# One trunk layer: delta-rule, sparse attention, pooling mixers, then squared-ReLU feed-forward

A Trainium2 kernel in Tile, and a series of changes to it. Each change is traced through the code, then its result is given.

The kernel splits fp32 operands into high and low F32R parts, and `mm3` sums three products per operand pair in PSUM. `side_by_side` advances several Python generators by weighted cost, so their instructions are traced interleaved. In the late part these are `attentions`, `out_gdn` and `out_begin`, which opens five groups of the last output pass before the last attention head is ready. A final loop finishes those groups, adds them into `x2`, normalises each token tile and transposes it into `h2h` and `h2l` for the blocked feed-forward. Tile orders all work by tile dependencies and slots, with 27 slots for tag "t" and one tag per PSUM bank, and `kp` keeps chosen instructions in program order.

## The inputs

The reference program's inputs, by name, type and shape:

~~~text
x: float32 [1, 512, 1024]
norm_mix: float32 [1, 1024]
w_in: float32 [1, 1024, 2974]
conv_w: float32 [1, 4, 1152]
a_log: float32 [1, 6]
dt_bias: float32 [1, 6]
gdn_norm: float32 [1, 64]
nsa_q_norm: float32 [1, 64]
nsa_k_norm: float32 [1, 3, 64]
cmp_pos: float32 [1, 2, 32, 64]
cmp_w1: float32 [1, 2, 2048, 256]
cmp_w2: float32 [1, 2, 256, 64]
pool_w: float32 [1, 4, 64, 64]
pool_scale: float32 [1, 256]
w_out: float32 [1, 1024, 1024]
norm_ffn: float32 [1, 1024]
w_ffn1: float32 [1, 1024, 4096]
w_ffn2: float32 [1, 4096, 1024]
~~~

## The kernel

This version passes the check below. Parts that the changes do not touch are left out, as marked.

~~~python
from contextlib import ExitStack
import concourse.bass as bass
import concourse.tile as tile
from concourse import mybir
from concourse.bass import ts
from concourse.masks import make_identity
from concourse._compat import with_exitstack
F32 = mybir.dt.float32
F32R = mybir.dt.float32r
BF16 = mybir.dt.bfloat16
F16 = mybir.dt.float16
U16 = mybir.dt.uint16
I32 = mybir.dt.int32
AF = mybir.ActivationFunctionType
ALU = mybir.AluOpType
AX = mybir.AxisListType
PSUM = bass.MemoryType.PSUM
P = 128
T = 512
D = 1024
NT = T // P
KC = D // P
DFF = 4096
H = 6
HD = 64
NEG = -1e30
EPS = 1e-6
def f32v(ap):
    return ap.bitcast(F32)
@with_exitstack
def trunk_kernel(ctx, tc, x, norm_mix, w_in, conv_w, a_log, dt_bias, gdn_norm, nsa_q_norm, nsa_k_norm,
                 cmp_pos, cmp_w1, cmp_w2, pool_w, pool_scale, w_out, norm_ffn, w_ffn1, w_ffn2, out):
    nc = tc.nc
    V, S, G, PE, SY = nc.vector, nc.scalar, nc.gpsimd, nc.tensor, nc.sync
    def pool(name, bufs, side="left", space=None, reuse="tile"):
        kw = {} if space is None else {"space": space}
        return tc.tile_pool(name=name, bufs=bufs, side=side, reuse_waits=reuse, **kw)
# ... lines 38 to 41 left out
    def nm(s):
        _n[0] += 1
        return f"{s}{_n[0]}"
    def banks(*ids):
        c = [0]
        def get():
            b_ = ids[c[0] % len(ids)]
            c[0] += 1
            return bank.tile([P, 512], F32, tag=f"b{b_}", name=nm("ps"))
        return get
# ... lines 52 to 55 left out
    def ctile(shape, dt, name):
        return cst.tile(shape, dt, tag=name, name=name)
    r2 = ctx.enter_context(pool("r2", 1))
    N2 = 27
    def t2(shape, name, dt=F32):
        return r2.tile(shape, dt, tag="t", name=nm(name), bufs=N2)
# ... lines 62 to 72 left out
    def bc(ap, name, n, tmp=True):
        t = xin.tile([P, n], F32, tag=name, name=name) if tmp else ctile([P, n], F32, name)
        SY.dma_start(t, ap.partition_broadcast(P))
        return t
    def rsqrt(y, a, n, p=P):
        V.tensor_single_scalar(y.bitcast(I32), a.bitcast(I32), 1, ALU.logical_shift_right)
        V.tensor_scalar(y.bitcast(I32), y.bitcast(I32), -1.0, float(0x5EF759DF - 0x80000000), ALU.mult, ALU.add)
        t = sml.tile([P, n], F32, tag=f"rs{n}", name=nm("rs"))[:p]
        for _ in range(3):
            if n == 1:
                V.scalar_tensor_tensor(t, y, a, y, ALU.mult, ALU.mult)
            else:
                V.tensor_tensor(t, y, y, ALU.mult)
                V.tensor_tensor(t, t, a, ALU.mult)
            V.scalar_tensor_tensor(y, t, -1.5, y, ALU.add, ALU.mult)
    late = []
    def load(parts, pl_=None, tag="", bufs=(1, 1, 4)):
# ... lines 90 to 92 left out
        hi, lo = (pl_.tile([P, nk, n], F32R, tag=t_ + tag, name=nm(t_), bufs=bufs[1]) for t_ in ("hi", "lo"))
        rs = []
        for k in range(0, nk, bufs[2]):
            r = pl_.tile([P, bufs[2], n], F32, tag="raw" + tag, name=nm("raw"), bufs=bufs[0])
# ... lines 97 to 101 left out
    def split(rs, hi, lo, e="AG"):
        for r, k in rs:
            {"A": S.copy, "V": V.tensor_copy, "G": G.tensor_copy}[e[0]](hi[:, k], r)
            {"V": V, "G": G}[e[1]].tensor_tensor(lo[:, k], r, f32v(hi[:, k]), ALU.subtract)
        return hi, lo
    def load_half(parts, tag="", bufs=(2, 2, 2), e="AG"):
        return split(*load(parts, tag=tag, bufs=bufs), e)
    def mm3(ps, ah, al, bh, bl, start, stop, **kw):
        PE.matmul(ps, ah, bh, start=start, stop=False, **kw)
        PE.matmul(ps, ah, bl, start=False, stop=False, **kw)
        PE.matmul(ps, al, bh, start=False, stop=stop, **kw)
    def split_rows(dst_h, dst_l, ps):
        S.copy(dst_h, ps)
        V.tensor_tensor(dst_l, ps, f32v(dst_h), ALU.subtract)
    kp = tc.keep_in_program_order
    def norm_sq(i):
        ss = sml.tile([P, 1], F32, tag="ss0", name=nm("ss"))
        sq = xin.tile([P, D], F32, tag="sq", name=nm("sq"))
        kp(S.activation(sq, xw[i], AF.Square, accum_out=ss))
        nr[i] = ss
    def norm_root(i):
        ss = nr[i]
        r, t = (sml.tile([P, 1], F32, tag=t_, name=nm(t_)) for t_ in ("r1", "rs1"))
# ... lines 125 to 135 left out
    def norm_b(i):
        scr = [t2([P, T], "scr") for _ in range(2)]
        for b in range(2):
            kp(V.scalar_tensor_tensor(scr[b], xt[i][b], nr[i][0], gmix[b], ALU.mult, ALU.mult))
        nps[i] = [pg() for _ in range(2)]
        for ps, sc in zip(nps[i], scr):
            for k in range(4):
                t_ = kp(PE.transpose(ps[:, ts(k, P)], sc[:, ts(k, P)], ident))
        return t_
    def norm_c(i):
        for q, ps in enumerate(nps[i]):
            c = slice(4 * q, 4 * q + 4), ts(i, P)
            p3 = ps.rearrange("p (k t) -> p k t", k=4)
            a_ = kp(S.copy(hTh[:, c[0], c[1]], p3))
            v_ = kp(V.tensor_tensor(hTl[:, c[0], c[1]], p3, f32v(hTh[:, c[0], c[1]]), ALU.subtract))
        return a_, v_
    hTh = hTp.tile([P, KC, T], F32R, tag="hTh", name="hTh")
    hTl = hTp.tile([P, KC, T], F32R, tag="hTl", name="hTl")
    win = w_in[0]
    slab_a = ([], [])
    def load_x(i):
        t = xin.tile([P, D], F32, tag=f"x{i}", name=f"x{i}")
        SY.dma_start(t, x[0, ts(i, P), :])
        xw[i] = t
        xt[i] = [t[:, ts(b, T)] for b in range(2)]
    def dma_a(q):
        rows = slice(512 * q, 512 * q + 512)
        return load([(0, win[rows, 1536:1804]), (268, win[rows, 2700:2718])], xin, f"a{q}")
    def hi_a(q):
        rs, hi, lo = ra[q]
        for r, k in rs:
            kp(S.copy(hi[:, k], r))
    def lo_a(q):
        rs, hi, lo = ra[q]
        for r, k in rs:
            kp(V.tensor_tensor(lo[:, k], r, f32v(hi[:, k]), ALU.subtract))
        for k in range(4):
            for c, t_ in enumerate((hi, lo)):
                slab_a[c].append(t_[:, k])
    xt, xw, ra, nr, nps = {}, {}, [], {}, {}
    onep = xin.tile([P, P], F32, tag="onep", name="onep")
    V.memset(onep, 1.0)
    one1 = xin.tile([1, 1], F32, tag="one1", name="one1")
# ... lines 179 to 190 left out
    BA = ctile([P, NT, 12], F32, "BA")
    gate = ctile([P, NT, 18], F32, "gate")
    aps = {}
    def proj_a(i, k0, k1):
        if k0 == 0:
            aps[i] = pm()
        ps = aps[i][:, :286]
        for k in range(k0, k1):
            ah, al = hTh[:, k, ts(i, P)], hTl[:, k, ts(i, P)]
            kp(PE.matmul(ps, ah, slab_a[0][k], start=k == 0, stop=False))
            kp(PE.matmul(ps, ah, slab_a[1][k], start=False, stop=False))
            kp(PE.matmul(ps, al, slab_a[0][k], start=False, stop=k == KC - 1))
    def block_mask(name, cond_pattern):
        t = ctile([P, P], F32, name)
        G.memset(t, 1.0)
        step, base, mult = cond_pattern
        G.affine_select(t, t, [[step, P]], ALU.is_ge, 0.0, base=base, channel_multiplier=mult)
        G.memset(t[0:64, 64:128], 0.0)
        G.memset(t[64:128, 0:64], 0.0)
        return t
# ... lines 211 to 215 left out
    lvf = xin.tile([P, 7, 64], F32, tag="lvf", name="lvf")
# ... lines 217 to 227 left out
    negf = xin.tile([P, P], F32, tag="negf", name="negf")
# ... lines 229 to 236 left out
    ngc = xin.tile([P, NT, 32], F32, tag="ngc", name="ngc")
# ... lines 238 to 274 left out
    vrow = xin.tile([78, P], F32, tag="vrow", name="vrow")
# ... lines 276 to 314 left out
    yTh, yTl = [None] * KC, [None] * KC
    def y_tiles(cs):
        for c in cs:
            yTh[c], yTl[c] = t2([P, T], f"yTh{c}", F32R), t2([P, T], f"yTl{c}", F32R)
# ... lines 319 to 322 left out
    VC = ctile([96, 2, 2, HD], F32R, "VC")
    KCT = ctile([P, 2, 64], F32R, "KCT")
    kr = gdp.tile([P, NT, H, HD], F32, tag="kr", name="kr")
    qr = gdp.tile([P, NT, H, HD], F32, tag="qr", name="qr")
    vb = gdp.tile([P, NT, H, HD], F32, tag="vb", name="vb")
    zt = gdp.tile([P, NT, H, HD], F32, tag="zt", name="zt")
    def heads(ap, n):
        return ap.rearrange("p (h d) -> p h d", h=n)
# ... lines 331 to 339 left out
    def chunks(parts):
        for q in range(2):
            nsl[0] += 1
            hi, lo = load_half([(c0, v[4 * P * q:4 * P * q + 4 * P]) for c0, v in parts], e="AV")
            yield [(4 * q + k, hi[:, k], lo[:, k]) for k in range(4)]
    def proj_tok(parts, done):
        pss = [pm() for _ in range(2)]
        for ws in chunks(parts):
            for b, ps in enumerate(pss):
                for k, wh, wl in ws:
                    for i in range(2):
                        for n_, (a_, w_) in enumerate(((hTh, wh), (hTh, wl), (hTl, wh))):
                            PE.matmul(ps[:, ts(i, 256)], a_[:, k, ts(2 * b + i, P)], w_,
                                      start=(k == 0 and n_ == 0 and i == 0),
                                      stop=(k == KC - 1 and n_ == 2 and i == 1), skip_group_check=True)
                    yield 0.64
        done([ps.rearrange("p (i n) -> p i n", i=2) for ps in pss])
    def proj_feat(cols, done):
        pss = [pm() for _ in cols]
        for ws in chunks([(P * f, win[:, c:c + P]) for f, c in enumerate(cols)]
                         if len(cols) == 1 or cols[1] != cols[0] + P else [(0, win[:, cols[0]:cols[0] + 2 * P])]):
            for f, ps in enumerate(pss):
                for k, wh, wl in ws:
                    mm3(ps, wh[:, ts(f, P)], wl[:, ts(f, P)], hTh[:, k], hTl[:, k], k == 0, k == KC - 1)
                    yield 0.64
        yield from done(pss)
    Fs = {}
    def windows(pss):
        for a, ps in enumerate(pss):
            for kv in range(2):
                F = t2([P, 528], f"F{a}{kv}")
                G.memset(F[:, 504:528], 0.0)
                src = ps[64 * kv:64 * kv + 64]
                S.copy(F[0:64, 0:512], src)
                S.copy(F[64:128, 0:511], src[:, 1:512])
                Fs[a, kv] = F
        yield 0
# ... lines 377 to 425 left out
    def unit_norm(kind):
        ss, dst = (ssk, kr) if kind == "k" else (ssq, qr)
        V.tensor_scalar(ss, ss, 0.5, 0.5 * EPS, ALU.mult, ALU.add)
        rs = ctile([P, NT, H], F32, f"rs{kind}")
        rsqrt(rs.rearrange("p i h -> p (i h)"), ss.rearrange("p i h -> p (i h)"), 24)
        if kind == "k":
            V.tensor_tensor(rs, rs, sbt, ALU.mult)
        else:
            V.tensor_scalar(rs, rs, 0.125, None, ALU.mult)
        for i in range(NT):
            V.tensor_tensor(dst[:, i], dst[:, i], rs[:, i].unsqueeze(2).to_broadcast([P, H, HD]), ALU.mult)
    def prep_heads(src, kg, qn, dst):
        n = len(dst)
        X = [t2([P, 4, P], "X") for _ in range(NT)]
        for b in range(2):
            scr = t2([P, 2, 4, HD], "qks")
            s_ = scr[:, :, 0:n]
            ss = sml.tile([P, 2, n], F32, tag=f"ssp{n}", name=nm("ss"))
            r = sml.tile([P, 2, n], F32, tag=f"rp{n}", name=nm("r"))
# ... lines 445 to 488 left out
    def compress_half(a, q):
# ... lines 490 to 502 left out
        w2 = cmp_.tile([P, 2, HD], F32, tag="w2", name=nm("w2"))
        S.dma_start(w2, cmp_w2[0, a].rearrange("(m p) d -> p m d", p=P))
        hid = cmp_.tile([P, 256], F32, tag="hid", name=nm("hid"))
# ... lines 506 to 509 left out
        hh = cmp_.tile([P, 128], F32, tag="hh", name=nm("hh"))
        ht = cmp_.tile([P, 128], F32, tag="ht", name=nm("ht"))
# ... lines 512 to 514 left out
        if a == 0:
# ... lines 516 to 518 left out
            kcs = cmp_.tile([64, HD], F32, tag="kcs", name=nm("kcs"))
            ss = sml.tile([P, 1], F32, tag="ss1", name=nm("ss"))
            r = sml.tile([P, 1], F32, tag="r1", name=nm("r"))
# ... lines 522 to 525 left out
            kx = cmp_.tile([64, 2, P], F32, tag="hid", name=nm("kx"))
# ... lines 527 to 542 left out
    PW = ctile([P, 2, P], F32, "PW")
# ... lines 544 to 547 left out
    def pooling(f, ps):
        A = t2([P, 528], "pA")
        M = t2([P, T], "pM")
# ... lines 551 to 570 left out
        S.activation(yTh[6 + f], pp, AF.Copy, scale=sc)
        V.scalar_tensor_tensor(yTl[6 + f], pp, sc, f32v(yTh[6 + f]), ALU.mult, ALU.subtract)
    def gate_z(c0, ps, src):
        for b in range(2):
            n = src[b].shape[-1]
            t = t2([P, 2, 256], "zs")[:, :, :n]
            S.activation(t, src[b], AF.Tanh, scale=0.5)
            zo = zt[:, 2 * b:2 * b + 2].rearrange("p i h d -> p i (h d)")[:, :, c0:c0 + n]
            V.scalar_tensor_tensor(zo, t, 1.0, src[b], ALU.add, ALU.mult)
            for i in range(2 * b, 2 * b + 2):
                z3 = zt[:, i, c0 // HD:(c0 + n) // HD, :]
                G.tensor_tensor(z3, z3, gnh.unsqueeze(1).to_broadcast([P, n // HD, HD]), ALU.mult)
    def vcopy(b0, pss):
        for i in range(NT):
            src = pss[i // 2][:, i % 2, 0:128].rearrange("p (k d) -> p k d", k=2)
            if i not in Vt:
                Vt[i] = t2([P, 4, HD], "Vt") if i == 2 else t2([P, 4, 2, HD], "Vt", F32R)
            if i == 2:
                S.copy(Vt[i][:, b0:b0 + 2], src)
            else:
                split_rows(Vt[i][:, b0:b0 + 2, 0], Vt[i][:, b0:b0 + 2, 1], src)
    def conv_slab(cols):
        fs = {"q": 0, "k": 384, "v": 768, "u": 2718}
        def done(pss):
            for (kind, j), ps in zip(cols, pss):
                if kind == "u":
                    pooling(j, ps)
                else:
                    conv(kind, j, ps)
                    if kind != "v" and j == 2:
                        unit_norm(kind)
                yield 0.5
        yield from proj_feat([fs[k] + P * j for k, j in cols], done)
# ... lines 604 to 606 left out
    GB = dict(kT=2, D1=2, LT=4, QK=4, qdT=4, tmp=3, gls=2, vn=2, S=3, L16=4)
    for a in range(2):
        GB.update({f"X{a}": 1, f"IX{a}": 1, f"TT1{a}": 1, f"T{a}": 4, f"R{a}": 2})
    def bch(r):
        return r.unsqueeze(2).to_broadcast([P, H, HD])
    def bs(m):
        return m.unsqueeze(1).to_broadcast([P, 6, 64])
    def w1t(shape, name, tag=None, dt=F32):
        tag = tag or name
        pl_ = gs if tag in ("LT", "QK", "qdT", "gls", "vn", "S", "tmp") else gt
        return pl_.tile(shape, dt, tag=tag, name=nm(name), bufs=GB[tag])
    def hcol(s_):
        return 2 * (s_ % 3) + s_ // 3
    def v6(ps):
        return ps[:, 0:384].rearrange("p (s c) -> p s c", s=6)
    def head_T(src):
        ps = pp_()
        for j in range(3):
            PE.transpose(ps[:, ts(j, P)], src[:, 2 * j:2 * j + 2, :].rearrange("p a d -> p (a d)"), ident)
        return ps[:, 0:384].rearrange("p (j a t) -> p j a t", j=3, a=2)
    def decayed(dst, kT, qT, dec):
        for hp in range(2):
            kk = pp_()
            for j in range(3):
                for p in range(2):
                    PE.matmul(kk[halves[p], ts(j, 64)], kT[halves[hp], j, p], qT[halves[hp], j, p], start=True, stop=True)
            yield 0.3
            ss = slice(3 * hp, 3 * hp + 3)
            V.tensor_tensor(dst[:, ss], kk[:, 0:192].rearrange("p (s c) -> p s c", s=3), dec[:, ss], ALU.mult)
    def gdn_prep_k(i):
# ... lines 637 to 641 left out
        de = pp_()
        PE.matmul(de[:, 0:384], sgt, gU.rearrange("p a j c -> p (a j c)"), start=True, stop=False, skip_group_check=True)
        PE.matmul(de[:, 0:384], identb, bs(nm64), start=False, stop=True, skip_group_check=True)
        yield 0.9
        D1, LT = w1t([P, 6, 64], "D1"), w1t([P, 6, 64], "LT")
# ... lines 647 to 653 left out
        L16 = w1t([P, 6, 64], "L16", "L16", F16)
        V.tensor_scalar(L16, LT, -1.0, None, ALU.mult)
        grp[i] = dict(kT=kT, D1=D1, LT=LT, L16=L16)
        have.add(("k", i))
    def gdn_prep_q(i):
        yield from until(("k", i))
        d = grp[i]
        kf, qf = kr[:, i], qr[:, i]
# ... lines 662 to 675 left out
        G.tensor_tensor(kf, kf, bch(egc[:, 0, i]), ALU.mult)
        have.add(("q", i))
    def sysmm(pb, lhsT, rhs):
        ps = pb()
        for s_ in range(6):
            for p in range(2):
                PE.matmul(ps[halves[p], ts(s_, 64)], lhsT(halves[p], s_), rhs(halves[p], s_), start=True, stop=True)
        return v6(ps)
    def at(t):
        return lambda h, s_: t[h, s_]
    WI = [[gt.tile([P, 6, 64], F16, tag=f"W{a}{m}", name=f"W{a}{m}") for m in range(7)] for a in range(2)]
    with tc.issue_after(gate1.ins):
        for ws in zip(*WI):
            for w_ in ws:
                V.tensor_copy(w_, bs(id16))
    def gdn_solve(i):
        d = grp[i]
        LT = d["LT"]
        ln = i % 2
        pb = (pga, pgb)[ln]
        def tl(name, tag, dt=F32):
            return w1t([P, 6, 64], name, f"{tag}{ln}", dt)
        T16, TT16 = WI[ln][0], WI[ln][6]
        V.copy_predicated(TT16, bs(lv[:, 6]), d["L16"])
        for m in range(6):
            W = WI[ln][m]
            yp = sysmm(pb, at(d["L16"]), (lambda h, s_: id16[h]) if m == 0 else at(T16))
            V.copy_predicated(W, bs(lv[:, m]), yp)
            yield 0.33
# ... lines 705 to 712 left out
        X, IX = tl("X", "X"), tl("IX", "IX")
        def residual():
            V.tensor_tensor(IX, bs(id2), X, ALU.subtract)
            r = tl("R", "R", F16)
            V.tensor_tensor(r, IX, sysmm(pb, lambda h, s_: LT[h, s_], at(X)), ALU.subtract)
            return r
        G.tensor_copy(X, T16)
# ... lines 720 to 732 left out
        yield 0.33
        yield from until(("q", i))
        ke = kr[:, i]
        S.mul(ke, sysmm(pb, lambda h, s_: ke[h, hcol(s_)], at(d["TT"])), -1.0)
        yield 0.8
    def gdn_step(t, St):
        sides = []
        for a in range(2):
            if 0 <= t - a < 2 * NT:
                i, p = divmod(t - a, 2)
                sides.append((grp[i], i, halves[p], halves[1 - p], 3 * a, slice(a, H, 2)))
        rows, nrows = (slice(0, P), slice(0, P)) if len(sides) == 2 else sides[0][2:4]
        ps = ps_()
        p3 = ps[:, 0:384].rearrange("p (a s c) -> p a s c", a=2, s=3)
        for j in range(3):
            for d, i, h, nh, s0, hs in sides:
                PE.matmul(ps[h, ts(j, HD)], d["TT"][h, s0 + j], vb[h, i, hcol(s0 + j)], start=(j == 0), stop=False,
                          skip_group_check=True)
        for j in range(3):
            for d, i, h, nh, s0, hs in sides:
                PE.matmul(ps[h, ts(j, HD)], kr[h, i, s0 + j], St[h, j], start=False, stop=(j == 2),
                          skip_group_check=True)
        yield 0.4
        vn = w1t([P, 3, HD], "vn")
        V.tensor_copy(vn[rows], p3[rows, 0])
        Sn = St
        if t < 2 * NT:
# ... lines 760 to 763 left out
            for j in range(3):
                for d, i, h, nh, s0, hs in sides:
                    PE.matmul(ps[nh, 192 + HD * j:192 + HD * j + HD], qr[h, i, hcol(s0 + j)], vn[h, j], start=True, stop=True)
            if t == 0:
                V.memset(Sn[sides[0][2]], 0.0)
            V.tensor_tensor(Sn[nrows], p3[nrows, 1], gls[nrows], ALU.add)
            yield 0.2
        for a_ in range(2):
            for j in range(3):
                for d, i, h, nh, s0, hs in sides:
                    PE.matmul(ps[h, ts(j, HD)], (d["qdT"][h, s0 // 3, j], d["QK"][h, s0 + j])[a_],
                              (St[h, j], vn[h, j])[a_], start=(j == 0 and a_ == 0), stop=(j == 2 and a_ == 1),
                              skip_group_check=True)
        for d, i, h, nh, s0, hs in sides:
            S.copy(vb[h, i, hs], p3[h, 0])
        yield 0.4
        return Sn
    def gdn_out(i):
        o = vb[:, i]
        sq = w1t([P, H, HD], "sq", "tmp")
        ss = sml.tile([P, H], F32, tag="ss6", name=nm("ss"))
        r = sml.tile([P, H], F32, tag="r6", name=nm("r"))
# ... lines 786 to 792 left out
        for j in range(3):
            PE.transpose(ps[:, ts(j, P)], o[:, 2 * j:2 * j + 2].rearrange("p a d -> p (a d)"), ident)
        for j in range(3):
            split_rows(yTh[j][:, ts(i, P)], yTl[j][:, ts(i, P)], ps[:, ts(j, P)])
    def now(gen):
        for _ in gen:
            pass
    def side_by_side(*tracks):
        tracks = [[0.0, n, g] for n, g in tracks]
        while tracks:
            blocked = set()
            while True:
                if len(blocked) == len(tracks):
                    blocked.clear()
                t = min((t for t in tracks if id(t) not in blocked), key=lambda t: t[0] / t[1])
                c = next(t[2], None)
                if c is None:
                    tracks.remove(t)
                    break
                if c >= 0:
                    t[0] += c
                    break
                blocked.add(id(t))
    def tok4(ps, n):
        return [p_.rearrange("p i (h d) -> p i h d", h=n) for p_ in ps]
    def slabs():
        yield from conv_slab((("q", 1), ("q", 2)))
        have.add("q")
        yield from proj_feat((1932, 2060), windows)
        flat.extend(flatten(a) for a in range(2))
        have.add("F")
        yield from conv_slab((("v", 0), ("v", 1)))
        yield from conv_slab((("v", 2), ("u", 0)))
        have.add("v")
        yield from conv_slab((("u", 1),))
        prep_heads([zt[:, 2 * b:2 * b + 2, 0:4] for b in range(2)], None, 4, (0, 1, 2, 3))
        yield from proj_tok([(0, win[:, 1804:1932]), (128, win[:, 2188:2316])],
                            lambda ps: prep_heads(tok4(ps, 4), 1, 2, (4, 5, 6, 8)))
        def kw(ps):
            vcopy(0, ps)
            prep_heads([p_[:, :, 128:256].rearrange("p i (h d) -> p i h d", h=2) for p_ in ps], 2, 0, (10, 12))
        yield from proj_tok([(0, win[:, 2316:2572])], kw)
        def vw(ps):
            vcopy(2, ps)
            gate_z(0, ps, [p_[:, :, 128:256] for p_ in ps])
        yield from proj_tok([(0, win[:, 2572:2700]), (128, win[:, 1152:1280])], vw)
        yield from proj_tok([(0, win[:, 1280:1536])], lambda ps: gate_z(128, ps, ps))
    grp, have = {}, set()
    def until(*names):
        while not have.issuperset(names):
            yield -1
    def in_turn(gens):
        gens = list(gens)
        while gens:
            for g_ in list(gens):
                c = next(g_, None)
                if c is None:
                    gens.remove(g_)
                else:
                    yield c
    def solves():
        for i in range(2):
            yield from gdn_prep_k(i)
        for ab in ((0, 1), (2, 3)):
            yield from until(*(("k", i) for i in ab))
            yield from in_turn(gdn_solve(i) for i in ab)
            have.add(ab)
    def preps():
        yield from until("q")
        for i in range(4):
            if i == 2:
                yield from gdn_prep_k(2)
                yield from gdn_prep_k(3)
            yield from gdn_prep_q(i)
    def scans():
        yield from until("v")
        St = w1t([P, 3, HD], "S")
        V.memset(St, 0.0)
        for t in range(2 * NT + 1):
            yield from until((0, 1) if t < 4 else (2, 3))
            if t == 4:
                y_tiles((0, 1, 2))
            St = yield from gdn_step(t, St)
    def compress():
        yield from until("F")
        for a in range(2):
            for q in range(2):
                yield from compress_half(a, q)
# ... lines 881 to 884 left out
    flat = []
    side_by_side((90, solves()), (100, preps()), (102.0, slabs()), (10, compress()), (80, scans()))
    for i in range(NT):
        gdn_out(i)
# ... lines 889 to 891 left out
    x2 = [x2p.tile([P, D], F32, tag=f"x2{i}", name=f"x2{i}") for i in range(NT)]
    wr = ctx.enter_context(pool("wr", 2, side="right"))
    nwe = ExitStack()
    nw = nwe.enter_context(pool("nw", 2, side="right"))
    wop = [nwe.enter_context(pool("wo4", 4, side="right"))]
    gd.close()
    wop.append(nwe.enter_context(pool("wo6", 6, side="right")))
    fe = ExitStack()
    wq = fe.enter_context(pool("wq", 2))
    pn, pt_, pa = banks(0, 1), banks(2, 6), banks(7, 3)
    def cmp_probs(kv):
        s3 = nw.tile([P, 12, 32], F32, tag="s3", bufs=1, name=nm("s3"))
        for i0 in range(0, 12, 6):
            sc = pn()
            for n_ in range(i0, i0 + 6):
                PE.matmul(sc[:, ts(n_ - i0, 64)], XT[3 * kv + n_ // 4][:, ts(n_ % 4, P)], KCT[:, kv], start=(n_ == i0),
                          stop=(n_ == i0 + 5), skip_group_check=True)
            sv = sc[:, 0:384].rearrange("p (s b n) -> p b s n", b=2, n=32)
            V.tensor_tensor(s3[:, i0:i0 + 6], sv[:, 0], ngcb3.rearrange("p (s n) -> p s n", n=32)[:, i0:i0 + 6], ALU.add)
            V.tensor_tensor(s3[:, i0:i0 + 6], sv[:, 1], s3[:, i0:i0 + 6], ALU.add)
        mx = sml.tile([P, 12], F32, tag="mx12", name=nm("mx"))
        sm = sml.tile([P, 12], F32, tag="sm12", name=nm("sm"))
        pc = nw.tile([P, NT, 3, 32], F32, tag="pc", bufs=1, name=nm("pc"))
# ... lines 915 to 925 left out
        V.tensor_tensor(pc.rearrange("p i g n -> p (i g) n"), pc.rearrange("p i g n -> p (i g) n"),
                        sm.unsqueeze(2).to_broadcast([P, 12, 32]), ALU.mult)
        tp = pt_()
        for i in range(NT):
            PE.transpose(tp[0:96, ts(i, P)], pc[:, i].rearrange("p g n -> p (g n)"), ident)
        pt = [nw.tile([96, T], F32R, tag=f"pcT{c}{kv}", bufs=1, name=nm("pcT")) for c in "hl"]
        split_rows(pt[0], pt[1], tp[0:96])
        return pt
    BLKS = ([(0, i) for i in range(4)], [(1, i) for i in range(1, 4)] + [(3, 3)], [(2, 2), (2, 3)])
    def probs(h, br, out):
        kv = h // 3
        kb = 6 + 4 * br + 2 * kv
        sm = sml.tile([P, NT], F32, tag="sm4", bufs=4, name=nm("sm"))
        for i in range(NT):
            n = (i + 1) * P
            sc = pn()
            PE.matmul(sc[:, 0:n], XT[h][:, ts(i, P)], XT[kb][:, 0:n], start=True, stop=False)
            PE.matmul(sc[:, 0:n], XT[h][:, ts(i, P)], XT[kb + 1][:, 0:n], start=False, stop=False)
            PE.matmul(sc[:, n - P:n], identb, negb, start=False, stop=True)
            mx = sml.tile([P, 1], F32, tag="mx", bufs=4, name=nm("mx"))
            V.tensor_reduce(mx, sc[:, 0:n], AX.X, ALU.max, negate=True)
            p_ = nw.tile([P, n], F32, tag=f"P{i}", name=nm("P"))
            S.activation(p_, sc[:, 0:n], AF.Exp, bias=mx, accum_out=sm[:, i:i + 1])
            out.append(p_)
            yield 0.11 * (i + 1)
        V.reciprocal(sm, sm)
        V.tensor_tensor(sm, sm, gate[:, :, 3 * h + 1 + br], ALU.mult)
        for i in range(NT):
            if i >= 2:
                S.mul(out[i], out[i], sm[:, i:i + 1])
            else:
                V.tensor_scalar(out[i], out[i], sm[:, i:i + 1], None, ALU.mult)
    def values(acc, h, br, Ps):
        for b, blks in enumerate(BLKS):
            n = len(blks) * P
            tp = pt_()
            for c, (k, i) in enumerate(blks):
                PE.transpose(tp[:, ts(c, P)], Ps[i][:, ts(k, P)], ident)
            if b == 2:
                pt = [nw.tile([P, n], F32, tag=f"pt{b}", name=nm("pt"))]
                S.copy(pt[0], tp[:, :n])
            else:
                pt = [nw.tile([P, n], F32R, tag=f"pt{c}{b}", name=nm("pt")) for c in "hl"]
                split_rows(pt[0], pt[1], tp[:, :n])
            yield 0.4
            c = 0
            while c < len(blks):
                k, i = blks[c]
                m = sum(1 for x_ in blks if x_[0] == k)
                for p_ in pt:
                    v_ = Vt[k][:, 2 * br + h // 3]
                    PE.matmul(acc[0:64 if b == 2 else P, i * P:(i + m) * P],
                              v_ if b == 2 else v_.rearrange("p c d -> p (c d)"),
                              p_[:, c * P:(c + m) * P], start=False, stop=(br == 1 and b == 2), skip_group_check=True)
                c += m
            yield 0.4
    def attentions():
        G.memset(f32v(VCz), 0.0)
        for h in range(H):
            r = slice(32 * (h % 3), 32 * (h % 3) + 32)
            S.copy(VCz[r, h], f32v(VC[r, h // 3]).rearrange("p c d -> p (c d)"))
        last = iter(())
        for h in range(H):
            if h % 3 == 0:
                pcT[h // 3] = cmp_probs(h // 3)
            acc = pa()
            for br in range(2):
                Ps = []
                yield from in_turn((probs(h, br, Ps), last))
                if (h, br) == (H - 1, 1):
                    have.add("scores")
                if br == 0:
                    for n_, p_ in enumerate(pcT[h // 3]):
                        PE.matmul(acc, VCz[:, h], p_, start=n_ == 0, stop=False, skip_group_check=True)
                last = values(acc, h, br, Ps)
            last = finish(last, h, acc)
        yield from last
    def finish(gen, h, acc):
        yield from gen
        a = halves[h % 2]
        if h % 2 == 0:
            os_[0] = nw.tile([P, T], F32, tag="o", bufs=1, name=nm("o"))
        o = os_[0]
        S.copy(o[a], acc[halves[1 - h % 2]])
        V.tensor_tensor(o[a], acc[a], o[a], ALU.add)
        have.add(("acc", h))
        if h % 2:
            y_tiles((3 + h // 2,))
            split_rows(yTh[3 + h // 2], yTl[3 + h // 2], o)
            have.add(("y", 3 + h // 2))
    os_ = {}
    pcT = {}
    VCz = nw.tile([96, H, P], F32R, tag="VCz", bufs=1, name="VCz")
    wo = {}
    def load_w(pl_, view, tag, e):
        n, m = view.shape[1:]
        hi, lo = (pl_.tile([P, n, m], F32R, tag=tag if tag == "wo" else t_ + tag, name=nm(t_ + tag)) for t_ in ("h", "l"))
        for k in range(0, n, 1024 // m):
            k = slice(k, k + 1024 // m)
            r = wr.tile([P, 1024 // m, m], F32, tag="raw", name=nm("raw"))
            SY.dma_start(r, view[:, k])
            split([(r, k)], hi, lo, e)
        return hi, lo
    def load_wo(*cs):
        for c in cs:
            wo[c] = load_w(wop[c < 4], w_out[0, ts(c, P), :].unsqueeze(1), "wo", "AV")
    w1s = []
    PASS = [(6,7),(0,1,2),(3,4,5)]
    def load_w1(q):
        return load_w(wq, w_ffn1[0, :, 256 * q:256 * q + 256].rearrange("(k p) n -> p k n", p=P), "w1", "AV")
    po = banks(4, 5), banks(4, 5, 6), banks(4, 5, 7, 0, 1)
    def out_mm(ps, cl, n0, n1, i, hf, keep=lambda m: m):
        cs = slice(512 * hf, 512 * hf + 512)
        for n_ in range(n0, n1):
            c = cl[n_]
            for m_, (a_, w_) in enumerate(((yTh, 0), (yTh, 1), (yTl, 0))):
                keep(PE.matmul(ps, a_[c][:, ts(i, P)], wo[c][w_][:, 0, cs], start=n_ == 0 and m_ == 0,
                               stop=n_ == len(cl) - 1 and m_ == 2))
    def out_add(ps, i, hf):
        cs = slice(512 * hf, 512 * hf + 512)
        V.tensor_tensor(x2[i][:, cs], ps, x2[i][:, cs], ALU.add)
    def out_tile(cl, i, hf):
        ps = po[cl[-1] < 6]()
        out_mm(ps, cl, 0, len(cl), i, hf)
        out_add(ps, i, hf)
    begun = []
    def out_begin():
        yield 7.7
        yield from until("w_out", ("y", 4))
        for g_ in range(5):
            if g_ in (2, 3):
                yield from until(("acc", 4) if g_ == 2 else "scores")
            begun.append(po[2]())
            for n_ in range(2):
                out_mm(begun[g_], PASS[-1], n_, n_ + 1, g_ // 2, g_ % 2)
                yield 0.2
    def out_part(cl, hf):
        for i in range(NT):
            out_tile(cl, i, hf)
            yield 0.64 * len(cl)
    def out_gdn():
        for cl in PASS[:-1]:
            load_wo(*cl)
            if cl is PASS[0]:
                for i in range(NT):
                    SY.dma_start(x2[i], x[0, ts(i, P), :])
            yield from until(*(("y", c) for c in cl if 2 < c < 6))
            for hf in range(2):
                yield from out_part(cl, hf)
        load_wo(*PASS[-1])
        have.add("w_out")
        w1s.extend(load_w1(q) for q in range(2))
    side_by_side((42, attentions()), (34, out_gdn()), (10, out_begin()))
    pt_, pm = banks(2, 3), banks(6, 0, 1)
    h2h = [t2([P, T], "h2h", F32R) for _ in range(KC)]
    h2l = [t2([P, T], "h2l", F32R) for _ in range(KC)]
    def x2_norm(i):
        sq = nw.tile([P, D], F32, tag="sq", bufs=1, name=nm("sq"))
        ss, r, t = (sml.tile([P, 1], F32, tag=t_, name=nm(t_)) for t_ in ("ssx", "rx", "tx"))
        S.activation(sq, x2[i], AF.Square, accum_out=ss)
        V.tensor_scalar(ss, ss, 0.5 / D, 0.5 * EPS, ALU.mult, ALU.add)
        V.tensor_single_scalar(r.bitcast(I32), ss.bitcast(I32), 1, ALU.logical_shift_right)
        V.tensor_scalar(r.bitcast(I32), r.bitcast(I32), -1.0, float(0x5EF759DF - 0x80000000), ALU.mult, ALU.add)
        for _ in range(3):
            (V if i == NT - 1 else G).tensor_scalar(t, r, r, ss, ALU.mult, ALU.mult)
            (V if i == NT - 1 else G).tensor_scalar(r, t, -1.5, r, ALU.add, ALU.mult)
        if i < NT - 1:
            xn = [f32v(nw.tile([P, T], F32R, tag=("pth0", "pth1", "ptl0")[i], name=nm("xn"))) for _ in range(2)]
            for hf in range(2):
                S.activation(xn[hf], x2[i][:, ts(hf, T)], AF.Copy, scale=r)
            return xn
        dg = nw.tile([P, P], F32, tag="dg", name=nm("dg"), bufs=4)
        V.tensor_scalar(dg, ident, r, None, ALU.mult)
        return dg
    def x2_T(i, dg):
        for hf in range(2):
            tp = pt_()
            for k in range(4):
                if i < NT - 1:
                    kp(PE.transpose(tp[:, ts(k, P)], dg[hf][:, ts(k, P)], ident))
                else:
                    kp(PE.matmul(tp[:, ts(k, P)], x2[i][:, ts(4 * hf + k, P)], dg, start=True, stop=True))
            ks = [(k, vT[:, 70 + k:71 + k], tp[:, ts(k % 4, P)]) for k in range(4 * hf, 4 * hf + 4)]
            for k, gk, t_ in ks:
                S.activation(h2h[k][:, ts(i, P)], t_, AF.Copy, scale=gk)
            for k, gk, t_ in ks:
                V.scalar_tensor_tensor(h2l[k][:, ts(i, P)], t_, gk, f32v(h2h[k][:, ts(i, P)]), ALU.mult, ALU.subtract)
    dg = {}
    for g_ in range(2 * NT):
        i, hf = divmod(g_, 2)
        ps = begun[g_] if g_ < 5 else po[2]()
        out_mm(ps, PASS[-1], 2 if g_ < 5 else 0, 3, i, hf, kp)
        out_add(ps, i, hf)
        if hf:
            dg[i] = x2_norm(i)
        if g_ == 6:
            x2_T(0, dg[0])
    for i in range(1, NT):
        x2_T(i, dg[i])
    nwe.close()
    gp = fe.enter_context(pool("gp", 1, side="right"))
    NE = 8
    FE = DFF // NE // P
    NP = FE // 2
    def ffn1(ps, w, f, tok):
        for k in range(KC):
            mm3(ps[:, tok], w[0][:, k, ts(f, P)], w[1][:, k, ts(f, P)], h2h[k][:, tok], h2l[k][:, tok],
                k == 0, k == KC - 1)
    def b_parts(src):
        hi, lo = (gp.tile([P, NP, T], F32R, tag=t_, name=nm(t_), bufs=6) for t_ in ("bh", "bl"))
        S.copy(hi, src)
        V.tensor_tensor(lo, src, f32v(hi), ALU.subtract)
        return hi, lo
    def a_parts(n, src):
        hi, lo = (t2([P, NP, 256], t_, F32R) if (n, t_) in IN_R2 else gp.tile([P, NP, 256], F32R, tag=f"{t_}{n}",
                                                                                name=nm(t_)) for t_ in ("ah", "al"))
        S.copy(hi, src)
        G.tensor_tensor(lo, src, f32v(hi), ALU.subtract)
        return hi, lo
    IN_R2 = [(n, "ah") for n in range(1, 8)] + [(n, "al") for n in (1, 2)]
    def w2_parts(e):
        raw = [gp.tile([P, NP, D], F32, tag=f"w2r{a}", name=nm("w2r")) for a in range(2)]
# ... lines 1148 to 1152 left out
        t1 = gp.tile([P, NP, T], F32, tag="t1", name=nm("t1"))
        B = {}
# ... lines 1155 to 1165 left out
        return B
    tok = [slice(0, 256), slice(256, 512)]
    acc = {}
    for e in range(NE):
        gF = gp.tile([P, NP, 2, T], F32, tag="gF", name=nm("gF"))
# ... lines 1171 to 1174 left out
        def relu2(ps, n):
            o = gF[:, n // 2, n % 2]
            S.activation(o, ps, AF.Relu)
            S.activation(o, o, AF.Square)
        n0 = 0
        if e == 0:
            pss = [pm() for _ in range(3)]
            for t_ in tok:
                for ps, (w, f) in zip(pss, fl):
                    ffn1(ps, w, f, t_)
            for n0, ps in enumerate(pss):
                relu2(ps, n0)
            n0 = 3
            pm = banks(4, 5)
        for n in range(n0, FE):
            ps = pm()
            ffn1(ps, *fl[n], slice(0, T))
            relu2(ps, n)
        B = w2_parts(e)
        (a11, a12), (a21, a22) = ([gF[:, :, f, t_] for f in range(2)] for t_ in tok)
        A = {}
        s1, s2, s4, s3 = (gp.tile([P, NP, 256], F32, tag="gS", name=nm("gS"), bufs=3) for _ in range(4))
# ... lines 1197 to 1207 left out
        X, Y, Z = (0, 1), (2, 3), (6, 7)
        for n, bk, first, outs in ((1, X, True, ((0, 0),)), (2, Z, True, ((0, 0),)), (5, Y, True, ((1, 1),)), (6, X, False, ((0, 1),)),
                                   (3, Y, False, ((0, 1),)), (7, X, False, ((1, 1),)), (4, X, False, ((1, 0),))):
            if first:
                for t_ in range(2):
                    acc[bk, t_] = bank.tile([P, 512], F32, tag=f"b{bk[t_]}", name=nm("ps"))
            for q in range(NP):
                for t_ in range(2):
                    c = ts(t_, P)
                    mm3(acc[bk, t_], A[n][0][:, q, c], A[n][1][:, q, c], B[n][0][:, q], B[n][1][:, q],
                        first and q == 0, q == NP - 1, skip_group_check=True)
            for th, d in outs:
                for t_ in range(2):
                    i, cs = 2 * th + t_, slice(512 * d, 512 * d + 512)
                    V.tensor_tensor(x2[i][:, cs], acc[bk, t_], x2[i][:, cs], ALU.add)
                    if e == NE - 1 and n in (2, 3, 7, 4):
                        SY.dma_start(out[0, ts(i, P), cs], x2[i][:, cs])
    fe.close()
_INS = ["x", "norm_mix", "w_in", "conv_w", "a_log", "dt_bias", "gdn_norm", "nsa_q_norm", "nsa_k_norm", "cmp_pos",
        "cmp_w1", "cmp_w2", "pool_w", "pool_scale", "w_out", "norm_ffn", "w_ffn1", "w_ffn2"]
_OUTS = [((1, 512, 1024), "float32")]
def kernel(**inputs):
# ... lines 1230 to 1236 left out
    for name in _INS:
        a = _np.ascontiguousarray(inputs[name])
        arrays[f"in_{name}_dram"] = a
        args.append(nc.dram_tensor(f"in_{name}_dram", a.shape, _mybir.dt.from_np(a.dtype), kind="ExternalInput").ap())
    for i, (shape, dtype) in enumerate(_OUTS):
        dt = _mybir.dt.from_np(_np.dtype(dtype))
        args.append(nc.dram_tensor(f"out_{i}_dram", shape, dt, kind="ExternalOutput").ap())
    with _tile.TileContext(nc, schedule_with_timeline_sim=True) as tc:
        trunk_kernel(tc, *args)
    r = _run(nc, [arrays], core_ids=[0])
    return r.results[0]["out_0_dram"]
~~~

## The check

Each version is built for the chip and then run in the instruction-level simulator with its race detector on. The run must end, and the outputs must be finite and agree with the reference within bounds. A version can fail by a data race (a PSUM bank conflict among them), a semaphore race, a deadlock, NaN or inf, wrong values, a read of memory that it has not written, or a refusal by the build. The simulator fills memory that was never written with NaN and refuses most reads of bytes that still belong to an earlier tile. Tile gives a tile its slot at its first write; tiles of one tag take their slots in the order in which the code first writes them, while other ready work may be reordered; a deadlock over slots is found when the kernel is built.

## Change 1, to the kernel above

~~~diff
--- before.py
+++ after.py
@@ -1089,11 +1089,6 @@
         for _ in range(3):
             (V if i == NT - 1 else G).tensor_scalar(t, r, r, ss, ALU.mult, ALU.mult)
             (V if i == NT - 1 else G).tensor_scalar(r, t, -1.5, r, ALU.add, ALU.mult)
-        if i < NT - 1:
-            xn = [f32v(nw.tile([P, T], F32R, tag=("pth0", "pth1", "ptl0")[i], name=nm("xn"))) for _ in range(2)]
-            for hf in range(2):
-                S.activation(xn[hf], x2[i][:, ts(hf, T)], AF.Copy, scale=r)
-            return xn
         dg = nw.tile([P, P], F32, tag="dg", name=nm("dg"), bufs=4)
         V.tensor_scalar(dg, ident, r, None, ALU.mult)
         return dg
@@ -1101,10 +1096,7 @@
         for hf in range(2):
             tp = pt_()
             for k in range(4):
-                if i < NT - 1:
-                    kp(PE.transpose(tp[:, ts(k, P)], dg[hf][:, ts(k, P)], ident))
-                else:
-                    kp(PE.matmul(tp[:, ts(k, P)], x2[i][:, ts(4 * hf + k, P)], dg, start=True, stop=True))
+                kp(PE.matmul(tp[:, ts(k, P)], x2[i][:, ts(4 * hf + k, P)], dg, start=True, stop=True))
             ks = [(k, vT[:, 70 + k:71 + k], tp[:, ts(k % 4, P)]) for k in range(4 * hf, 4 * hf + 4)]
             for k, gk, t_ in ks:
                 S.activation(h2h[k][:, ts(i, P)], t_, AF.Copy, scale=gk)
~~~

The change makes `x2_norm` return the scaled identity `dg` for every token tile, and has `x2_T` form every transpose as a matmul of `x2[i]` with `dg`, dropping the `xn` tiles. Two things are to be checked: whether each `dg` tile keeps its slot until its last matmul in `x2_T`, and whether the `kp` order lets every matmul get its `dg` and `tp` without a circular wait.

`x2_norm` asks for tag "dg" with `bufs=4`, and the loop calls it only under `if hf:`, once for each of the four token tiles. Four tiles meet four slots, so no `dg` takes another's slot. The readers are the eight matmuls per tile in `x2_T`, all traced before `nwe.close()`. Each takes F32 `x2[i]` and F32 `dg` and writes its own 128 columns with `start=True, stop=True`, so no partial sum can be lost.

The kept order on TensorE is groups 0 to 6, `x2_T(0, dg[0])`, group 7, then `x2_T` for tiles 1 to 3. `dg[0]` follows the `out_add` of groups 0 and 1, and `dg[3]` that of groups 6 and 7, always earlier in that order. `tp` alternates over banks 2 and 3, freed by the reads of `S.activation` and `V.scalar_tensor_tensor`. Those write 16 "t" tiles while group 7 still needs six of `yTh` and `yTl`: 22 of 27. No kept matmul waits for a later one.

Verdict: it passes the check.

Result: the version passed the check.

## Change 2, on top of change 1

~~~diff
--- before.py
+++ after.py
@@ -992,8 +992,6 @@
             for br in range(2):
                 Ps = []
                 yield from in_turn((probs(h, br, Ps), last))
-                if (h, br) == (H - 1, 1):
-                    have.add("scores")
                 if br == 0:
                     for n_, p_ in enumerate(pcT[h // 3]):
                         PE.matmul(acc, VCz[:, h], p_, start=n_ == 0, stop=False, skip_group_check=True)
@@ -1008,7 +1006,6 @@
         o = os_[0]
         S.copy(o[a], acc[halves[1 - h % 2]])
         V.tensor_tensor(o[a], acc[a], o[a], ALU.add)
-        have.add(("acc", h))
         if h % 2:
             y_tiles((3 + h // 2,))
             split_rows(yTh[3 + h // 2], yTl[3 + h // 2], o)
@@ -1033,14 +1030,16 @@
     PASS = [(6,7),(0,1,2),(3,4,5)]
     def load_w1(q):
         return load_w(wq, w_ffn1[0, :, 256 * q:256 * q + 256].rearrange("(k p) n -> p k n", p=P), "w1", "AV")
-    po = banks(4, 5), banks(4, 5, 6), banks(4, 5, 7, 0, 1)
-    def out_mm(ps, cl, n0, n1, i, hf, keep=lambda m: m):
+    po = banks(4, 5), banks(4, 5, 6), banks(4, 5, 0, 1, 6)
+    def out_mm(ps, cl, n0, n1, i, hf):
         cs = slice(512 * hf, 512 * hf + 512)
+        last = []
         for n_ in range(n0, n1):
             c = cl[n_]
             for m_, (a_, w_) in enumerate(((yTh, 0), (yTh, 1), (yTl, 0))):
-                keep(PE.matmul(ps, a_[c][:, ts(i, P)], wo[c][w_][:, 0, cs], start=n_ == 0 and m_ == 0,
-                               stop=n_ == len(cl) - 1 and m_ == 2))
+                last.append(PE.matmul(ps, a_[c][:, ts(i, P)], wo[c][w_][:, 0, cs], start=n_ == 0 and m_ == 0,
+                                      stop=n_ == len(cl) - 1 and m_ == 2))
+        return last
     def out_add(ps, i, hf):
         cs = slice(512 * hf, 512 * hf + 512)
         V.tensor_tensor(x2[i][:, cs], ps, x2[i][:, cs], ALU.add)
@@ -1053,8 +1052,6 @@
         yield 7.7
         yield from until("w_out", ("y", 4))
         for g_ in range(5):
-            if g_ in (2, 3):
-                yield from until(("acc", 4) if g_ == 2 else "scores")
             begun.append(po[2]())
             for n_ in range(2):
                 out_mm(begun[g_], PASS[-1], n_, n_ + 1, g_ // 2, g_ % 2)
@@ -1076,7 +1073,7 @@
         have.add("w_out")
         w1s.extend(load_w1(q) for q in range(2))
     side_by_side((42, attentions()), (34, out_gdn()), (10, out_begin()))
-    pt_, pm = banks(2, 3), banks(6, 0, 1)
+    pt_, pm = banks(3, 7), banks(2, 0, 1)
     h2h = [t2([P, T], "h2h", F32R) for _ in range(KC)]
     h2l = [t2([P, T], "h2l", F32R) for _ in range(KC)]
     def x2_norm(i):
@@ -1106,7 +1103,8 @@
     for g_ in range(2 * NT):
         i, hf = divmod(g_, 2)
         ps = begun[g_] if g_ < 5 else po[2]()
-        out_mm(ps, PASS[-1], 2 if g_ < 5 else 0, 3, i, hf, kp)
+        for m_ in out_mm(ps, PASS[-1], 2 if g_ < 5 else 0, 3, i, hf):
+            kp(m_)
         out_add(ps, i, hf)
         if hf:
             dg[i] = x2_norm(i)
~~~

The change drops the "scores" and `("acc", 4)` waits from `out_begin`, reassigns the PSUM banks of `po[2]`, `pt_` and `pm`, and applies `kp` after `out_mm` returns. Two things are to be checked: whether no later `pn()` or `pt_()` tile of `attentions` needs a bank that `begun` still holds, and whether `kp` on the returned list keeps the matmuls in an order that can be scheduled.

`pn` is `banks(0, 1)`, and `probs` draws four tiles from it, two of them in bank 0. `side_by_side` advances the track with the smallest `t[0] / t[1]`. A `probs` yields 1.10 and a `values` 2.4, so head 5 enters `br` 1 at 36.1/42 = 0.8595. `out_begin` reaches `g_` = 2 at (7.7 + 4 × 0.2)/10 = 0.85; its `until` names came at 25.6/34 = 0.753 and 29.1/42 = 0.693. So `begun[2]`, third in `banks(4, 5, 0, 1, 6)`, takes bank 0 before those last scores.

The scores wait for bank 0. `begun[2]` frees it at `out_add`, after its c = 5 matmuls read `yTh[5]`. `finish` writes `yTh[5]` only after `values` has used these very scores. The circle is closed. `begun[4]` in bank 6 blocks the last `values` likewise, but is traced later, at 0.93.

The list given to `kp` for `begun[2]` holds only c = 5 matmuls. Whatever order is recorded, they stand behind `yTh[5]`, so the build deadlocks on bank 0.

Verdict: it deadlocks.

Result: the version deadlocked.

~~~text
DeadlockException: Deadlock detected!
Tile raw1118_6346 (needed by I-6347, InstDMACopy from kernel.py::1023) is waiting for a slot of tag 'raw' of pool 'wr' (bufs=2); all of that tag's slots are held by raw1114_6336, raw1115_6340.
Tile hw11112_6334 (needed by I-6338, InstTensorCopy from kernel.py::104) is waiting for a slot of tag 'hw1' of pool 'wq' (bufs=2); all of that tag's slots are held by hw1949_5483, hw1953_5493.
Tile ps986_5609 (needed by I-5610, InstMatmult from kernel.py::942) is waiting for a slot of tag 'b0' of pool 'bank' (bufs=1); all of that tag's slots are held by ps983_5599.
Tile ps998_5647 (needed by I-5648, InstMatmult from kernel.py::1040) is waiting for a slot of tag 'b1' of pool 'bank' (bufs=1); all of that tag's slots are held by ps992_5629.
[cut]
~~~

## Change 3, on top of change 1

~~~diff
--- before.py
+++ after.py
@@ -992,8 +992,6 @@
             for br in range(2):
                 Ps = []
                 yield from in_turn((probs(h, br, Ps), last))
-                if (h, br) == (H - 1, 1):
-                    have.add("scores")
                 if br == 0:
                     for n_, p_ in enumerate(pcT[h // 3]):
                         PE.matmul(acc, VCz[:, h], p_, start=n_ == 0, stop=False, skip_group_check=True)
@@ -1033,14 +1031,16 @@
     PASS = [(6,7),(0,1,2),(3,4,5)]
     def load_w1(q):
         return load_w(wq, w_ffn1[0, :, 256 * q:256 * q + 256].rearrange("(k p) n -> p k n", p=P), "w1", "AV")
-    po = banks(4, 5), banks(4, 5, 6), banks(4, 5, 7, 0, 1)
-    def out_mm(ps, cl, n0, n1, i, hf, keep=lambda m: m):
+    po = banks(4, 5), banks(4, 5, 6), banks(4, 5, 0, 1, 6)
+    def out_mm(ps, cl, n0, n1, i, hf):
         cs = slice(512 * hf, 512 * hf + 512)
+        last = []
         for n_ in range(n0, n1):
             c = cl[n_]
             for m_, (a_, w_) in enumerate(((yTh, 0), (yTh, 1), (yTl, 0))):
-                keep(PE.matmul(ps, a_[c][:, ts(i, P)], wo[c][w_][:, 0, cs], start=n_ == 0 and m_ == 0,
-                               stop=n_ == len(cl) - 1 and m_ == 2))
+                last.append(PE.matmul(ps, a_[c][:, ts(i, P)], wo[c][w_][:, 0, cs], start=n_ == 0 and m_ == 0,
+                                      stop=n_ == len(cl) - 1 and m_ == 2))
+        return last
     def out_add(ps, i, hf):
         cs = slice(512 * hf, 512 * hf + 512)
         V.tensor_tensor(x2[i][:, cs], ps, x2[i][:, cs], ALU.add)
@@ -1053,8 +1053,6 @@
         yield 7.7
         yield from until("w_out", ("y", 4))
         for g_ in range(5):
-            if g_ in (2, 3):
-                yield from until(("acc", 4) if g_ == 2 else "scores")
             begun.append(po[2]())
             for n_ in range(2):
                 out_mm(begun[g_], PASS[-1], n_, n_ + 1, g_ // 2, g_ % 2)
@@ -1076,7 +1074,7 @@
         have.add("w_out")
         w1s.extend(load_w1(q) for q in range(2))
     side_by_side((42, attentions()), (34, out_gdn()), (10, out_begin()))
-    pt_, pm = banks(2, 3), banks(6, 0, 1)
+    pt_, pm = banks(3, 7), banks(2, 0, 1)
     h2h = [t2([P, T], "h2h", F32R) for _ in range(KC)]
     h2l = [t2([P, T], "h2l", F32R) for _ in range(KC)]
     def x2_norm(i):
@@ -1106,7 +1104,8 @@
     for g_ in range(2 * NT):
         i, hf = divmod(g_, 2)
         ps = begun[g_] if g_ < 5 else po[2]()
-        out_mm(ps, PASS[-1], 2 if g_ < 5 else 0, 3, i, hf, kp)
+        for m_ in out_mm(ps, PASS[-1], 2 if g_ < 5 else 0, 3, i, hf):
+            kp(m_)
         out_add(ps, i, hf)
         if hf:
             dg[i] = x2_norm(i)
~~~

The change drops the "scores" flag and both mid-loop waits of `out_begin`, gives `po[2]`, `pt_` and `pm` other PSUM banks, and applies `kp` to the list `out_mm` returns. Two things are to be checked: whether `kp` on that list preserves a schedulable matmul order, and whether banks 0, 1 and 6 have no further `attentions` tile to serve once `begun` takes them.

For `g_ < 5` the final loop calls `out_mm` with n0 = 2, so the list handed to `kp` holds three matmuls of c = 5, all reading `yTh[5]` or `yTl[5]`. Whatever order is recorded on it, these matmuls cannot start before `finish` for head 5 has written those tiles. The matter is settled earlier, at the banks.

`out_begin` now waits only for "w_out" and `("y", 4)`, which `side_by_side` sees at 25.6/34 = 0.753 and 29.1/42 = 0.693; `("acc", h)` is added but nobody asks for it. After 7.7 and four yields of 0.2, `g_` = 2 opens at 0.85 and takes bank 0 from `banks(4, 5, 0, 1, 6)`. Head 5's second `probs` starts at 36.1/42 = 0.8595, and two of its four `pn()` tiles need bank 0.

These scores wait for `begun[2]`, `begun[2]` waits for `yTh[5]`, and `yTh[5]` waits for `values` on these scores. Bank 6, taken by `begun[4]` at 0.93 ahead of the last `pt_()` tiles, repeats the fault later. The build deadlocks over bank 0.

Verdict: it deadlocks.

Result: the version deadlocked.

~~~text
DeadlockException: Deadlock detected!
Tile raw1118_6346 (needed by I-6347, InstDMACopy from kernel.py::1024) is waiting for a slot of tag 'raw' of pool 'wr' (bufs=2); all of that tag's slots are held by raw1114_6336, raw1115_6340.
Tile hw11112_6334 (needed by I-6338, InstTensorCopy from kernel.py::104) is waiting for a slot of tag 'hw1' of pool 'wq' (bufs=2); all of that tag's slots are held by hw1949_5483, hw1953_5493.
Tile ps986_5609 (needed by I-5610, InstMatmult from kernel.py::942) is waiting for a slot of tag 'b0' of pool 'bank' (bufs=1); all of that tag's slots are held by ps983_5599.
Tile ps998_5647 (needed by I-5648, InstMatmult from kernel.py::1041) is waiting for a slot of tag 'b1' of pool 'bank' (bufs=1); all of that tag's slots are held by ps992_5629.
[cut]
~~~
